# A change to a kernel

A Trainium2 kernel in raw Bass. Each change is traced through the code before it is run; then its result is given, and at the end why.

## The inputs

From the reference program:

~~~python
D_MODEL = 1024
BATCH = 1
SEQ = 256
DEPTH = 2
DEC_BATCH = 8
DEC_SEQ = 4
PAST_LEN = 2048
PAGE_SIZE = 128
MIX_WIDTH = D_MODEL
CONV_WIDTH = MIX_WIDTH // 2
CONV_K = 3
DN_HEADS = 4
DN_HEAD_DIM = (MIX_WIDTH - CONV_WIDTH) // DN_HEADS
DN_WIDTH = DN_HEADS * DN_HEAD_DIM
DN_CONV_K = 4
DN_CHUNK = 64
D_FF = 2816
N_EXPERTS = 8
TOP_K = 2
D_EXPERT = D_FF // 2
N_DENSE = (DEPTH + 1) // 2
N_MOE = DEPTH // 2
DEEPNORM_ALPHA = (2.0 * DEPTH) ** 0.25
DEEPNORM_BETA = (8.0 * DEPTH) ** -0.25
LN_EPS = 1e-5
RMS_EPS = 1e-6
OFF_CB = 0
OFF_CC = OFF_CB + CONV_WIDTH
OFF_CH = OFF_CC + CONV_WIDTH
OFF_QKV = OFF_CH + CONV_WIDTH
OFF_Z = OFF_QKV + 3 * DN_WIDTH
OFF_BETA = OFF_Z + DN_WIDTH
OFF_A = OFF_BETA + DN_HEADS
P_TOTAL = OFF_A + DN_HEADS
kernel_name = 'hymba_conv_gdn_deepnorm_adaln_step'
F32 = jnp.float32
_drawn_inputs = setup_inputs
def setup_inputs(seed: int = 0) -> dict:
    key = jax.random.key(seed)
    ks = jax.random.split(key, 32)
    nrm = jax.random.normal
    d = D_MODEL
    dt = jnp.exp(jax.random.uniform(ks[10], (DEPTH, DN_HEADS), F32, np.log(1e-3), np.log(1e-1)))
    return {
        'x_prompt': nrm(ks[0], (BATCH, SEQ, d), F32),
        'x_sample': nrm(ks[1], (DEC_BATCH, DEC_SEQ, d), F32),
        'state_conv': nrm(ks[2], (DEPTH, DEC_BATCH, CONV_K - 1, CONV_WIDTH), F32),
        'state_dn_conv': nrm(ks[3], (DEPTH, DEC_BATCH, DN_CONV_K - 1, 3 * DN_WIDTH), F32),
        'state_dn': 0.1 * nrm(ks[4], (DEPTH, DEC_BATCH, DN_HEADS, DN_HEAD_DIM, DN_HEAD_DIM), F32),
        'c_prompt': nrm(ks[5], (BATCH, d), F32),
        'c_sample': nrm(ks[6], (DEC_BATCH, d), F32),
        'w_in': nrm(ks[7], (DEPTH, d, P_TOTAL), F32) * d ** -0.5,
        'conv_w': nrm(ks[8], (DEPTH, CONV_K, CONV_WIDTH), F32) * CONV_K ** -0.5,
        'dn_conv_w': nrm(ks[9], (DEPTH, DN_CONV_K, 3 * DN_WIDTH), F32) * DN_CONV_K ** -0.5,
        'a_log': jnp.log(jax.random.uniform(ks[11], (DEPTH, DN_HEADS), F32, 1.0, 16.0)),
        'dt_bias': dt + jnp.log(-jnp.expm1(-dt)),
        'dn_norm_w': 1.0 + 0.02 * nrm(ks[12], (DEPTH, DN_HEAD_DIM), F32),
        'w_out': nrm(ks[13], (DEPTH, MIX_WIDTH, d), F32) * MIX_WIDTH ** -0.5 * DEEPNORM_BETA,
        'w_ada': nrm(ks[14], (DEPTH, d, 6 * d), F32) * d ** -0.5 * 0.2,
        'b_ada': 0.02 * nrm(ks[15], (DEPTH, 6 * d), F32),
        'ln_g': 1.0 + 0.02 * nrm(ks[16], (DEPTH, 2, d), F32),
        'ln_b': 0.02 * nrm(ks[17], (DEPTH, 2, d), F32),
        'w_ff_gate': nrm(ks[18], (N_DENSE, d, D_FF), F32) * d ** -0.5,
        'w_ff_up': nrm(ks[19], (N_DENSE, d, D_FF), F32) * d ** -0.5,
        'w_ff_down': nrm(ks[20], (N_DENSE, D_FF, d), F32) * D_FF ** -0.5 * DEEPNORM_BETA,
        'w_router': nrm(ks[21], (N_MOE, d, N_EXPERTS), F32) * d ** -0.5,
        'b_router': 0.01 * nrm(ks[22], (N_MOE, N_EXPERTS), F32),
        'w_exp_gate': nrm(ks[23], (N_MOE, N_EXPERTS, d, D_EXPERT), F32) * d ** -0.5,
        'w_exp_up': nrm(ks[24], (N_MOE, N_EXPERTS, d, D_EXPERT), F32) * d ** -0.5,
        'w_exp_down': nrm(ks[25], (N_MOE, N_EXPERTS, D_EXPERT, d), F32) * D_EXPERT ** -0.5 * DEEPNORM_BETA,
    }
def setup_inputs(seed=0):
    import zlib
    import numpy as np
    out = dict(_drawn_inputs(seed))
    spreads = {}
    factors = {'dn_norm_w': 7.359, 'b_router': 4.078}
    for name, (base, spread) in spreads.items():
        noise = np.random.default_rng([zlib.crc32(name.encode()), seed]).standard_normal(out[name].shape)
        drawn = base * np.exp(spread * noise) if base else spread * noise
        out[name] = jnp.asarray(drawn.astype(out[name].dtype))
    for name, factor in factors.items():
        out[name] = (out[name] * factor).astype(out[name].dtype)
    return out
~~~

## The kernel

This version passes the check below. Parts that the changes do not touch are left out, as marked.

~~~python
from contextlib import ExitStack
import concourse.bass as bass
from concourse import mybir
F32 = mybir.dt.float32
F32R = mybir.dt.float32r
ALU = mybir.AluOpType
ACT = mybir.ActivationFunctionType
AX_X = mybir.AxisListType.X
P = 128
D = 1024
KT = D // P
NP_ = 256
# ... lines 13 to 36 left out
NU = 9
DEC = 8
C1U = [1, 3, 5, 7, 8]
BLK = 2048
RAW = 6
SPLIT = 2
W_IN = [('k', 8), ('k', 9), ('q', 6), ('q', 7), ('v', 10), ('v', 11),
        ('z', 12), ('z', 13), ('c', 2), ('h', 4), ('c', 3), ('h', 5), ('b', 0), ('b', 1)]
ADA_CB = 6 * D // 512
# ... lines 46 to 52 stand in the diff
XDB = D // 256
XB = XUP + 2 * XDB
XRAW = 8
XSPLIT = 4
TT = 96
NTT = N // TT
# ... lines 59 to 63 left out
SPREAD = []
for _r in range(DENSE, NE):
    SLOT_OFF[_r] = sum(w_ for _, _, w_ in SLOTS)
    _rest = CAPS[_r] - P
    assert _rest <= P // 2
# ... lines 69 to 78 left out
NSLOT = sum(w_ for _, _, w_ in SLOTS)
TILES = {r: [i for i, t in enumerate(SLOTS) if t[0] == r] for r in range(DENSE, NE)}
# ... lines 81 to 103 left out
def columns(i, w_):
    step = 512 // SPREAD[i]
    return [(a, min(a + step, w_)) for a in range(0, w_, step)]
# ... lines 107 to 110 left out
    n_ = SLOTS[i][2]
# ... lines 112 to 119 left out
XG = x_blocks()
NX = len(XG)
XFIRST = [next(g for g, t in enumerate(XG) if t[0] == r) for r in range(NE)]
REST = [g for g, t in enumerate(XG) if t[0] >= DENSE and len(TILES[t[0]]) > 1]
# ... lines 124 to 130 left out
def steps_of():
# ... lines 132 to 136 left out
    def more_ada(n=1):
        for _ in range(n):
# ... lines 139 to 150 left out
    for l in range(DEPTH):
# ... lines 152 to 159 left out
        fill = [(m, t) for m in range(6, 14) for t in range(2)]
        def filler(n=1):
            for _ in range(n):
# ... lines 163 to 165 left out
        def solve(k, lev):
            s.append((k, l, lev, 'A'))
            s.append((k, l, lev, 'B'))
            if lev == 2:
                s.append((k, l, lev, 'C'))
        def one(*names):
            for name in names:
                s.append((name, l))
# ... lines 174 to 211 left out
        solve('X', 2)
        cv('v', 0)
        tile(l, 5, 0)
        solve('Y', 2)
        cv('v', 1)
        tile(l, 5, 1)
        solve('X', 4)
        one('gi')
        more_ada()
        solve('Y', 4)
# ... lines 222 to 225 left out
        solve('X', 8)
        one('qd')
        filler()
        solve('Y', 8)
        s.append(('st_out', l, 0))
        more_ada()
        solve('X', 16)
        s.append(('st_out', l, 1))
        filler()
        solve('Y', 16)
# ... lines 236 to 238 left out
        solve('X', 32)
        one('v8')
        filler()
        solve('Y', 32)
        more_ada()
        solve('X', 64)
        filler()
        solve('Y', 64)
# ... lines 247 to 289 left out
        if l == 0:
# ... lines 291 to 294 left out
            assert not ada
# ... lines 296 to 299 left out
    assert not ada and not last
# ... lines 301 to 306 left out
def banks_of(step):
    k = step[0]
    one = lambda *b: {x: 1 for x in b}
# ... lines 310 to 313 left out
    if k == 'ada':
        return one(4) if ada_ends(*step[1:]) else {}
# ... lines 316 to 321 left out
    if k in ('pt', 'wo'):
        return one(step[3])
# ... lines 324 to 332 left out
        return one(2, 3, 6)
    if k == 'tokv':
        return one(7, 2, 3)
    if k == 'att':
        return one(6, 7, 2)
    if k == 'kk':
# ... lines 339 to 346 stand in the diff
        return one(2, 3, 6)
    if k == 'c0':
        return one(7, 2, 3)
    if k == 'c1':
        return one(6, 3)
    if k == 'c2':
# ... lines 353 to 367 left out
        elif s[0] in ('pt', 'wo') and s[3] == 0:
# ... lines 369 to 403 left out
        LOADS += [('lo', _m + _b) for _b in range(FFN_BLOCKS)]
    for _b, _k in banks_of(_s).items():
        _f[_b] += _k
def slot_freed(slot):
    kind, v = LOADS[max(x for x in range(len(LOADS)) if x % RAW == slot)]
    if kind == 'lo':
# ... lines 410 to 415 stand in the diff
    return [(e, slice(64 * e, 64 * e + 32), slice(64 * e + 32, 64 * e + 64)) for e in range(2)]
def rep(ap, at, n):
    a = ap.unsqueeze(at)
    shape = list(a.shape)
    shape[at] = n
    return a.broadcast_to(shape)
def program(nc, ins, outs, steps=None):
    steps = STEPS if steps is None else steps
    with ExitStack() as ctx:
# ... lines 425 to 431 left out
        bank = [ctx.enter_context(nc.psum_tensor(f"bank{i}", [P, 512], F32)) for i in range(8)]
        full = [S(f"bank_full{i}") for i in range(8)]
        read = [S(f"bank_read{i}") for i in range(8)]
# ... lines 435 to 459 left out
        lev = {s: sb(f"lev{s}", [P, P]) for s in [1] + LEVELS}
# ... lines 461 to 466 left out
        par = sb("par", [P, 2, 2, NU])
# ... lines 468 to 474 left out
        base = nc.sbuf_base
        base = (base + 63) // 64 * 64
        limit = nc.sbuf_usable_end
        def at(name, off, shape, dt=F32):
            n = 1
            for x in shape[1:]:
                n *= x
            assert base + 4 * (off + n) <= limit, (name, base + 4 * (off + n) - limit)
            return nc.alloc_sbuf_tensor_at(name, shape, dt, offset=base + 4 * off)
        U = P * NU
# ... lines 485 to 489 left out
        T_O = o; o += U
        TT_O = o; o += U
        ATT_O = o; o += U
        KD_O = o; o += U
        VB_O = o; o += U
# ... lines 495 to 503 left out
        SD = at("SD", EXT_O, [P, NSEQ, H, P])
        QKV = at("QKV", QKV_O, [P, QT, N])
        M = nc.alloc_sbuf_tensor_at("M", [P, NU, P], F32, offset=uh_at)
        MT = nc.alloc_sbuf_tensor_at("MT", [P, NU, P], F32, offset=uh_at + 4 * U)
        V = at("V", QKV_O + 2 * U, [P, NU, P])
        OT = at("OT", QKV_O, [P, H, N])
# ... lines 510 to 518 stand in the diff
        NSC = at("NSC", QKV_O + 2 * U, [2 * 9, CT * P])
        ATT = at("ATT", ATT_O, [P, NU, P])
        RB = at("RB", ATT_O, [P, H, N])
        SIN = nc.alloc_sbuf_tensor_at("SIN", [3 * NSEQ, QT * P + CW], F32, offset=hi_at + 4 * BLK)
        SQQ = nc.alloc_sbuf_tensor_at("SQQ", [P, H, N], F32, offset=hi_at + 4 * BLK)
        KD = at("KD", KD_O, [P, NU, P])
        SQ = at("SQ", KD_O, [P, H, N])
        VB = at("VB", VB_O, [P, NU, P])
        GU = at("GU", VB_O, [P, NU, P])
# ... lines 528 to 536 left out
        X = nc.alloc_sbuf_tensor_at("X", [P, NU, P], F32, offset=hi_at)
        SQO = at("SQO", CB_O, [P, H, N])
        EG = at("EG", EG_O, [P, 5, P])
        CTM = nc.alloc_sbuf_tensor_at("CTM", [P, 2, N], F32, offset=hi_at + 4 * U)
        YTM = at("YTM", R_O, [P, CE])
        WIH = nc.alloc_sbuf_tensor_at("WIH", [P, KT, N], F32R, offset=uh_at)
        WIL = at("WIL", T_O, [P, KT, N], F32R)
# ... lines 544 to 552 left out
        XSQ = at("XSQ", TT_O, [P, KT, N])
        LNM = at("LNM", TT_O + KT * N, [P, N])
        LNR = at("LNR", TT_O + KT * N + N, [P, N])
        WTM = at("WTM", TT_O + KT * N + 2 * N, [P, 2, NS])
        UAB = at("UAB", TT_O + KT * N + 2 * N + 2 * NS, [P, 2, KT, 1 + NSEQ])
        XAB = at("XAB", TT_O + KT * N + 2 * N + 2 * NS + 2 * KT * (1 + NSEQ), [P, 2, KT])
# ... lines 559 to 565 left out
        def at_m(name, off, shape, dt=F32):
# ... lines 567 to 569 left out
            assert mask_at + 4 * (off + n) <= limit, (name, mask_at + 4 * (off + n) - limit)
# ... lines 571 to 633 left out
        def turned(r, ci):
# ... lines 635 to 637 left out
            for f in range(0, CHUNK[ci], 2):
                n_f = min(2, CHUNK[ci] - f)
                out.append((slice(4 * ci + f, 4 * ci + f + n_f), slice(0, w_),
                            bank[b0 + f // 2][:, 0:n_f * w_].rearrange("p (f w) -> p f w", f=n_f)))
            return out
        def x_lo(dve, g):
# ... lines 644 to 646 left out
            dve.tensor_tensor(lo_x[g % XRAW][:, 0:XG[g][2] * XG[g][3]], x_raw(g),
                              hi_x[g % XSPLIT][:, 0:XG[g][2] * XG[g][3]].bitcast(F32),
                              ALU.subtract).then_inc(S("x_lo_made"), 1)
        def walk(fn):
            fills = [0] * 8
            for i, s in enumerate(steps):
# ... lines 653 to 662 left out
        def _(sp):
# ... lines 664 to 676 left out
            def step(s, i, base):
# ... lines 678 to 752 left out
                elif k == 'moe':
                    wg, wu, wd = ins['w_exp_gate'], ins['w_exp_up'], ins['w_exp_down']
                    for g, (r, b, kk, w_) in enumerate(XG):
# ... lines 756 to 782 left out
            walk(step)
        @block.gpsimd
        def _(pool):
# ... lines 786 to 817 left out
            for s in [1] + LEVELS:
                v = lev[s][:, :].rearrange("p (b h j) -> p b h j", h=2, j=s)
# ... lines 820 to 844 left out
            for l in range(DEPTH):
                pool.wait_ge(S("vx_made"), l + 1)
                for q in range(2):
                    s4 = slice(4 * q, 4 * q + 4)
                    for h in range(H):
                        dec = EG[:, 4, h * NS:h * NS + NS].rearrange("p (s t) -> p s t", t=NT)[:, s4, NT - 1]
                        op = pool.tensor_tensor(SD[:, s4, h, :], SD[:, s4, h, :], rep(dec, 2, P), ALU.mult)
# ... lines 852 to 857 left out
        def _(pe):
            def fill(base, b, nth=1):
                if base[b] + nth - 1 > 0:
                    pe.wait_ge(read[b], base[b] + nth - 1)
# ... lines 862 to 873 left out
            def x_tiles(b, t, g, xh, xl, start=True, stop=True):
                _, _, kk, w_ = XG[g]
# ... lines 876 to 881 left out
            def slot_tiles(out, g, xh, xl, start, stop):
                _, _, kk, w_ = XG[g]
# ... lines 884 to 890 left out
            def rest_block(g):
# ... lines 892 to 921 left out
                for k in range(kk):
                    for q, (c0, c1) in enumerate(columns(i, w_)):
# ... lines 924 to 950 left out
            def step(s, i, base):
# ... lines 952 to 1090 left out
                elif k == 'sp':
                    pe.wait_ge(S("o_norm" if s[2] == 'o' else "norm_made"), l + 1 if s[2] == 'o' else 2 * l + 1 + (s[2] == 'q'))
                    src = RBO if s[2] == 'o' else RB
                    for h, b in enumerate((2, 3, 6, 7)):
# ... lines 1095 to 1097 left out
                elif k == 'gc':
                    pe.wait_ge(S("g_made"), l + 1)
                    fill(base, 2)
                    g = small[:, 64:64 + NU]
# ... lines 1102 to 1115 left out
                elif k == 'tokk' or k == 'tokv':
# ... lines 1117 to 1121 left out
                    for q, b in enumerate((2, 3, 6) if k == 'tokk' else (7, 2, 3)):
                        fill(base, b)
                        for x, u in enumerate([4 * q + y for y in range(4)] if q < 2 else [8]):
                            src = KV8[:, 0 if k == 'tokk' else 1, :] if u == DEC else \
# ... lines 1126 to 1128 left out
                elif k == 'att' or k == 'kk':
# ... lines 1130 to 1133 left out
                    for q, b in enumerate((6, 7, 2) if k == 'att' else (3, 6, 7)):
                        fill(base, b)
                        for x, u in enumerate([4 * q + y for y in range(4)] if q < 2 else [8]):
                            t0 = 0 if k == 'att' else H
                            if u == DEC:
                                wk, xq = KV8[:, 0, :], QKV[:, t0:t0 + H, NP_:N]
                            else:
                                cols = slice((u % 2) * P, (u % 2) * P + P)
                                wk, xq = QKV[:, H + u // 2, cols], QKV[:, t0 + u // 2, cols]
                            mm = pe.matmul(bank[b][:, x * P:x * P + P], wk, xq, start=True, stop=True)
                        mm.then_inc(full[b], 1)
                elif k == 'mt':
                    pe.wait_ge(S("m_made"), l + 1)
                    for q, b in enumerate((2, 3, 6)):
                        fill(base, b)
# ... lines 1149 to 1163 stand in the diff
                        for x, u in enumerate(us):
                            for to, up, down in corners(s[2]):
                                mm = pe.matmul(bank[GRP[s[3]][to]][down, x * s[2]:x * s[2] + s[2]], MT[up, u, down], Tm[up, u, up],
                                               start=True, stop=True)
                                if x == len(us) - 1:
                                    mm.then_inc(full[GRP[s[3]][to]], 1)
                elif k == 'Y' and s[2] >= 32:
                    us = GRP[s[3]][2]
                    for to in ((0, 1) if s[2] == 32 else (0,)):
                        pe.wait_ge(read[GRP[s[3]][to]], base[GRP[s[3]][to]])
                    for to in ((0, 1) if s[2] == 32 else (1,)):
                        fill(base, GRP[s[3]][to])
                    for x, u in enumerate(us):
                        v = slice(x * s[2], x * s[2] + s[2])
                        for to, up, down in corners(s[2]):
                            b = GRP[s[3]][to if s[2] == 32 else 1]
                            if s[2] == 32:
                                pe.matmul(bank[b][down, v], TTm[down, u, down], X[down, u, up], start=True, stop=True)
                            mm = pe.matmul(bank[b][up, v], X[down, u, up], TTm[down, u, down], start=True, stop=True)
# ... lines 1183 to 1199 stand in the diff
                    fill(base, 2)
                    for h in range(H):
                        mm = pe.matmul(bank[2][:, h * P:h * P + P], R[:, h, :], TTm[:, 2 * h + 1, :], start=True, stop=True)
                    mm.then_inc(full[2], 1)
                    fill(base, 3)
                    pe.matmul(bank[3][:, 0:P], R[:, 4, :], TTm[:, DEC, :], start=True, stop=True).then_inc(full[3], 1)
                    fill(base, 6)
                    for h in range(H):
                        mm = pe.matmul(bank[6][:, h * P:h * P + P], TTm[:, 2 * h, :], VB[:, 2 * h, :], start=True, stop=True)
                    mm.then_inc(full[6], 1)
                elif k == 'c0':
# ... lines 1211 to 1223 left out
                    for x, m_ in enumerate((WM, QM)):
# ... lines 1225 to 1230 left out
                elif k == 'c1':
                    pe.wait_ge(read[2], base[2])
                    fill(base, 6)
                    for h in range(H):
                        pe.matmul(bank[6][:, h * P:h * P + P], TTm[:, 2 * h + 1, :], VB[:, 2 * h + 1, :], start=True, stop=False)
# ... lines 1236 to 1238 left out
                    pe.matmul(bank[3][:, 0:P], TTm[:, DEC, :], VB[:, DEC, :], start=True, stop=True).then_inc(full[3], 1)
                elif k == 'c2':
# ... lines 1241 to 1252 left out
                    pe.matmul(bank[3][:, 0:P], V[:, DEC, :], ATT[:, DEC, :], start=True, stop=False)
                    pe.matmul(bank[3][:, 0:P], WQ[:, 1, :], ident[:, :], start=False, stop=True).then_inc(full[3], 1)
                elif k == 'su':
# ... lines 1256 to 1259 left out
                    for h, b in enumerate((2, 3, 6, 7)):
                        pe.matmul(bank[b][:, :], KD[32 * h:32 * h + 32, DEC, :],
# ... lines 1262 to 1350 left out
                elif k == 'moe':
# ... lines 1352 to 1397 left out
                    for v, u in enumerate(UG_ORDER):
# ... lines 1399 to 1411 left out
                        for x, ut in enumerate((UTH, UTL)):
# ... lines 1413 to 1495 left out
                    def turn_rest(r, ci):
# ... lines 1497 to 1506 left out
                        for j, fs in enumerate(rest_tiles(i, ci)):
# ... lines 1508 to 1511 left out
                    def scatter(r, pair, banks):
                        for x, b in enumerate(banks):
# ... lines 1514 to 1519 left out
                        for i in TILES[r][1:]:
                            w_ = SLOTS[i][2]
                            for x, b in enumerate(banks):
                                d = 2 * pair + x
                                step = 512 // SPREAD[i]
                                q, c = d % 4 * P // step * w_, d // 4 * step + d * P % step
# ... lines 1526 to 1601 left out
                    for h in range(2):
                        pe.wait_ge(S("ysl_made"), halves_of(2 * (NE - DENSE) - 1 + h))
                        for c in range(3):
                            to = bank[Y_BANKS[c, h]][0:Y_ROWS[c], :]
                            v = slice(c * P, c * P + Y_ROWS[c])
# ... lines 1607 to 1609 left out
            walk(step)
        @block.scalar
        def _(act):
            def got(base, b, nth=1):
                act.wait_ge(full[b], base[b] + nth)
# ... lines 1615 to 1644 left out
            def step(s, i, base):
# ... lines 1646 to 1677 left out
                elif k == 'ba':
                    got(base, 7)
                    act.copy(pb[:, 0:N - NS], bank[7][:, 0:NP_])
                    act.copy(pb[:, NP_:NP_ + P].rearrange("p (h t) -> p h t", h=H), rep(bank[7][:, NP_:N], 1, H)).then_inc(read[7], 1)
# ... lines 1682 to 1760 left out
                elif k == 'tokk' or k == 'tokv':
# ... lines 1762 to 1764 left out
                    for q, b in enumerate((2, 3, 6) if k == 'tokk' else (7, 2, 3)):
                        got(base, b)
                        for x, u in enumerate([4 * q + y for y in range(4)] if q < 2 else [8]):
# ... lines 1768 to 1770 left out
                elif k == 'mt':
                    for q, b in enumerate((2, 3, 6)):
                        got(base, b)
                        us = slice(4 * q, 4 * q + 4) if q < 2 else slice(8, 9)
                        w_ = (us.stop - us.start) * P
                        act.copy(MT[:, us, :], bank[b][:, 0:w_]).then_inc(read[b], 1)
# ... lines 1777 to 1849 left out
                elif k == 'moe':
                    act.wait_ge(S("logits_made"), 1)
                    act.copy(pb[:, 0:N], bank[6][:, 0:N]).then_inc(S("logits_copied"), 1)
                    def ut_hi(x):
                        act.wait_ge(S("ut_full"), x + 1)
                        v = slice(x // NTT * 512, x // NTT * 512 + 512)
# ... lines 1856 to 1872 left out
                    for g in range(XFIRST[DENSE]):
# ... lines 1874 to 1896 left out
                        if r == DENSE - 1 and b == XUP + 1:
                            w_ = SLOTS[TILES[DENSE][0]][2]
                            v = slice(SLOTS[TILES[DENSE][0]][1], SLOTS[TILES[DENSE][0]][1] + w_)
                            act.activation(UGH[:, :, 0:w_], UG[:, :, v], ACT.Copy).then_inc(S("ugh_made"), 1)
                    for g in range(XFIRST[DENSE], NX):
# ... lines 1902 to 1911 left out
                        if len(TILES[r]) > 1 and b in (4, 8, 12):
# ... lines 1913 to 1915 left out
                            for j, fs in enumerate(rest_tiles(i, ci)):
# ... lines 1917 to 1945 left out
                        if b == 13 and r + 1 < NE:
                            act.wait_ge(S("x_mm"), XFIRST[r] + SUP)
                            w_ = SLOTS[TILES[r + 1][0]][2]
                            v = slice(SLOTS[TILES[r + 1][0]][1], SLOTS[TILES[r + 1][0]][1] + w_)
# ... lines 1950 to 1956 left out
                        elif b in (16, 17):
                            h = b - 16
                            act.wait_ge(S("x_mm"), g + 1)
                            for t, i in enumerate(TILES[r]):
# ... lines 1961 to 1975 left out
            walk(step)
# ... lines 1977 to 1979 left out
        def _(dve):
# ... lines 1981 to 1986 left out
            def got(base, b, nth=1):
                dve.wait_ge(full[b], base[b] + nth)
# ... lines 1989 to 1991 left out
            def add_scaled(src, d, l, g, tmp):
# ... lines 1993 to 1995 left out
                then(dve.tensor_tensor(tmp.rearrange("p (s t) -> p s t", s=NSEQ),
                                       src[:, NP_:N].rearrange("p (s t) -> p s t", s=NSEQ),
                                       rep(gate[:, 1:], 2, NT), ALU.mult))
                return dve.tensor_tensor(xT[:, d, NP_:N], tmp, xT[:, d, NP_:N], ALU.add)
            def make_u(U, fac, add, q):
                d = slice(2 * q, 2 * q + 2)
                v = U[:, d, NP_:N].rearrange("p k (s t) -> p k s t", s=NSEQ)
                xs = xT[:, d, NP_:N].rearrange("p k (s t) -> p k s t", s=NSEQ)
                dve.tensor_tensor(v, xs, rep(fac[:, d, 1:], 3, NT), ALU.mult).then_inc(S("u_scaled"), 1)
                count_u[0] += 1
                for d_ in (2 * q, 2 * q + 1):
                    dve.tensor_scalar(U[:, d_, 0:NP_], xT[:, d_, 0:NP_], fac[:, d_, 0:1], add[:, d_, 0:1],
                                      ALU.mult, ALU.add)
                dve.wait_ge(S("u_scaled"), count_u[0])
                dve.tensor_tensor(v, v, rep(add[:, d, 1:], 3, NT), ALU.add).then_inc(S("u_made"), 1)
            def u_low(l, q):
                dve.wait_ge(S("uh_made"), QTR * l + q + 1)
                v = slice(2 * q, 2 * q + 2)
                dve.tensor_tensor(UL[:, v, :], U32[:, v, :], UH[:, v, :].bitcast(F32), ALU.subtract).then_inc(S("u_split"), 1)
            def w_low(l, d, x):
                dve.wait_ge(S("w_hi"), KT * l + W_HI.index(d) + 1)
                dve.tensor_tensor(WIL[:, d, :], x, WIH[:, d, :].bitcast(F32), ALU.subtract).then_inc(S("w_split"), 1)
            def low(n, m, r, b):
# ... lines 2019 to 2021 left out
                dve.tensor_tensor(lo[s_][:, 0:cols], raw[:, (n + b) % RAW, 0:cols],
                                  hi[s_][:, 0:cols].bitcast(F32), ALU.subtract).then_inc(S("lo_made"), 1)
# ... lines 2024 to 2028 left out
            def step(s, i, base):
# ... lines 2030 to 2032 left out
                w = lambda j, n_=NU: small[:, j:j + n_]
# ... lines 2034 to 2037 left out
                elif k == 'params':
# ... lines 2039 to 2047 left out
                    then(dve.tensor_tensor(PTM[:, :, :], p4, rep(hm[:, :], 1, 4), ALU.mult))
# ... lines 2049 to 2054 left out
                elif k == 'adaT':
                    c = s[2]
                    got(base, 5)
                    for x in range(2 if paired(l, c) else 4):
# ... lines 2059 to 2064 left out
                        bias = rep(pT[:, 0, l * 48 + d0:l * 48 + d0 + 4], 2, 9)
# ... lines 2066 to 2081 left out
                elif k == 'ba2':
# ... lines 2083 to 2089 left out
                    then(dve.tensor_tensor(t8, tk[:, 2, :, :], rep(hm[:, :], 1, 2), ALU.mult))
# ... lines 2091 to 2094 left out
                elif k == 'gb':
# ... lines 2096 to 2101 left out
                    dve.tensor_tensor(GU[:, 0:8, :], rep(tri[:, :], 1, 8), rep(small[:, 64:72], 2, P), ALU.mult)
                    dve.tensor_scalar(GU[:, 8, :], tri4[:, :], small[:, 72:73], None, ALU.mult).then_inc(S("g_made"), 1)
                elif k in ('pt', 'wo'):
# ... lines 2105 to 2116 left out
                    else:
                        what, blk_ = W_IN[s[2]]
                        if what == 'h':
                            j = (blk_ - 4) * 2 + t
                            got(base, b)
                            for x, (dst, sl) in enumerate(zip(halves(CH[:, j, :], CK - 1), (slice(0, NP_), slice(NP_, N)))):
# ... lines 2123 to 2170 left out
                elif k == 'norm':
                    q0 = 0 if s[2] == 'q' else H
                    for h, b in enumerate((2, 3, 6, 7)):
# ... lines 2174 to 2185 left out
                elif k == 'gs':
# ... lines 2187 to 2189 left out
                    then(dve.tensor_tensor(w(160), w(176), w(144), ALU.subtract))
# ... lines 2191 to 2197 left out
                    for u in range(NU):
                        src = bank[(3, 6, 7)[u // 4]][:, (u % 4) * P:(u % 4) * P + P]
                        dve.tensor_scalar(GS[:, u, :], src, w(144 + u, 1), 0.0, ALU.subtract, ALU.max)
                        op = dve.tensor_scalar(GI[:, u, :], src, w(144 + u, 1), 0.0, ALU.subtract, ALU.min)
# ... lines 2202 to 2205 left out
                elif k == 'gx':
# ... lines 2207 to 2209 left out
                    dve.tensor_tensor(GS[:, 0:8, :], GS[:, 0:8, :], rep(lows[:, :], 1, 8), ALU.mult)
                    then(dve.tensor_tensor(GS[:, 8, :], GS[:, 8, :], lows4[:, :], ALU.mult))
                elif k == 'gi':
                    dve.wait_ge(S("gi_exp"), l + 1)
                    dve.tensor_tensor(GI[:, 0:8, :], GI[:, 0:8, :], rep(tri[:, :], 1, 8), ALU.mult)
# ... lines 2215 to 2225 left out
                elif k == 'tokk':
                    for q, b in enumerate((2, 3, 6)):
                        dve.wait_ge(S("kd_bank"), 3 * l + q + 1)
                        for x, u in enumerate([4 * q + y for y in range(4)] if q < 2 else [8]):
# ... lines 2230 to 2232 left out
                elif k == 'att':
                    for q, b in enumerate((6, 7, 2)):
                        got(base, b)
                        us = slice(4 * q, 4 * q + 4) if q < 2 else slice(8, 9)
                        w_ = (us.stop - us.start) * P
                        dve.tensor_tensor(ATT[:, us, :], bank[b][:, 0:w_].rearrange("p (u t) -> p u t", t=P), GI[:, us, :],
                                          ALU.mult).then_inc(read[b], 1)
                elif k == 'kk':
                    for u in range(NU):
# ... lines 2242 to 2250 left out
                    dve.wait_ge(read[7], base[7] + 1)
                    dve.nop().then_inc(S("m_made"), 1)
                elif k == 'tm':
                    then(dve.tensor_tensor(Tm[:, :, :], M[:, :, :], rep(lev[1][:, :], 1, NU), ALU.mult))
                    then(dve.tensor_tensor(Tm[:, :, :], rep(ident[:, :], 1, NU), Tm[:, :, :], ALU.subtract))
                    dve.wait_ge(read[6], base[6])
# ... lines 2257 to 2262 stand in the diff
                    if s[2] >= 32:
                        for to, up, down in corners(s[2]):
                            b = GRP[s[3]][to]
                            got(base, b)
                            dve.tensor_copy(X[down, us[0]:us[0] + n_, up],
                                            bank[b][down, 0:n_ * s[2]].rearrange("p (u t) -> p u t", u=n_)).then_inc(read[b], 1)
# ... lines 2269 to 2278 stand in the diff
                    if s[2] >= 32:
                        for to, up, down in corners(s[2]):
                            b = GRP[s[3]][to if s[2] == 32 else 1]
                            got(base, b)
                            src = lambda rows: bank[b][rows, 0:n_ * s[2]].rearrange("p (u t) -> p u t", u=n_)
                            if s[2] == 32:
                                v = Tm[down, us[0]:us[0] + n_, up]
                                dve.tensor_tensor(v, v, src(down), ALU.subtract)
                            v = TTm[up, us[0]:us[0] + n_, down]
                            dve.tensor_tensor(v, v, src(up), ALU.subtract).then_inc(read[b], 1)
                        for to, _, _ in corners(s[2]):
# ... lines 2290 to 2301 stand in the diff
                                    bank[6][:, :].rearrange("p (h t) -> p h t", h=H)).then_inc(read[6], 1)
                elif k == 'c0':
                    got(base, 2)
                    dve.tensor_copy(SP[:, :, :], bank[2][:, :].rearrange("p (h t) -> p h t", h=H)).then_inc(read[2], 1)
                    got(base, 3)
                    dve.tensor_copy(WQ[:, :, :], bank[3][:, 0:2 * P].rearrange("p (x j) -> p x j", x=2)).then_inc(read[3], 1)
                elif k == 'c1':
# ... lines 2309 to 2312 left out
                    dve.tensor_tensor(V[:, DEC, :], bank[3][:, 0:P], WQ[:, 0, :], ALU.subtract).then_inc(read[3], 1)
                    dve.wait_ge(read[3], base[3] + 1)
                    dve.tensor_tensor(VX[:, :, :], rep(V[:, DEC, :], 1, NSEQ), rep(mask8[:, :], 2, P),
# ... lines 2316 to 2331 left out
                elif k == 'sa':
                    q = s[2]
                    s4 = slice(4 * q, 4 * q + 4)
                    dve.wait_ge(S("sd_decayed"), 2 * l + q + 1)
                    for h, b in enumerate((2, 3, 6, 7)):
# ... lines 2337 to 2342 left out
                elif k == 'og':
                    nw = pT[:, 1, 64 + l:65 + l]
                    dve.wait_ge(S("o_z"), l + 1)
                    for h, b in enumerate((2, 3, 6, 7)):
# ... lines 2347 to 2353 left out
                elif k == 'lnm':
# ... lines 2355 to 2357 left out
                    for q in range(QTR):
                        v = xT[:, 2 * q:2 * q + 2, :]
                        dve.tensor_tensor(v, v, rep(LNM[:, :], 1, 2), ALU.subtract).then_inc(S("x_centred"), 1)
# ... lines 2361 to 2365 left out
                elif k == 'nu':
# ... lines 2367 to 2373 left out
                    dve.tensor_tensor(UAB[:, 0, :, :], sc_, rep(g_, 2, 1 + NSEQ), ALU.mult)
                    then(dve.tensor_tensor(UAB[:, 1, :, :], sc_, rep(b_, 2, 1 + NSEQ), ALU.mult))
# ... lines 2376 to 2385 left out
                    def scale(q):
                        v = xT[:, 2 * q:2 * q + 2, :]
                        dve.tensor_tensor(v, v, rep(LNR[:, :], 1, 2), ALU.mult).then_inc(S("x_scaled_ln"), 1)
# ... lines 2389 to 2401 left out
                elif k == 'ffn':
                    dve.wait_ge(S("sd_stored"), 16)
                    dve.wait_ge(S("sp_stored"), 16)
                    def finish(r, c):
# ... lines 2406 to 2418 left out
                        dve.tensor_tensor(HL[:, bass.ds(j * 2, 2), :], HF[:, :, :], HH[:, bass.ds(j * 2, 2), :].bitcast(F32),
                                          ALU.subtract).then_inc(S("h_split"), 1)
# ... lines 2421 to 2439 left out
                elif k == 'moe':
# ... lines 2441 to 2447 left out
                    def first_of(src, top, dst):
                        then(dve.tensor_tensor(EQ[:, :, :], src, rep(top, 2, NE), ALU.is_equal))
                        then(dve.tensor_tensor(EQ[:, :, :], EQ[:, :, :], rep(IDX[0:TT, :], 1, NTT), ALU.mult))
                        then(dve.tensor_reduce(red, EQ[:, :, :], AX_X, ALU.max))
                        then(dve.tensor_tensor(dst[:, :, :], EQ[:, :, :], rep(red, 2, NE), ALU.is_equal))
                    first_of(lg, top, SEL)
                    dve.tensor_tensor(PR[:, :, :], lg, rep(top, 2, NE), ALU.subtract).then_inc(S("logits_shifted"), 1)
# ... lines 2455 to 2459 left out
                    def ut_lo(x):
                        dve.wait_ge(S("uth_made"), x + 1)
                        v = slice(x // NTT * 512, x // NTT * 512 + 512)
                        dve.tensor_tensor(UTL[:, x % NTT, v], bank[x][0:TT, :], UTH[:, x % NTT, v].bitcast(F32),
                                          ALU.subtract).then_inc(S("utl_made"), 1)
# ... lines 2465 to 2469 left out
                    then(dve.tensor_tensor(RNX[:, :, :], rep(KEY[:, :], 1, NE), rep(KEY[:, :], 2, NE), ALU.is_le))
                    then(dve.tensor_reduce(NLE[:, :], RNX[:, :, :], AX_X, ALU.add))
                    then(dve.tensor_tensor(RNK[:, :, :], rep(NLE[:, :], 1, NE), rep(idx, 2, NE), ALU.is_equal))
                    then(dve.tensor_tensor(POSM[:, :, :], bank[6][0:TT, 4 * NE:7 * NE].rearrange("p (c j) -> p c j", c=NTT),
                                           SEL[:, :, :], ALU.mult))
                    rank_of = rep(RNK[:, :, :], 1, NTT)
                    then(dve.tensor_tensor(PP[:, :, :, :], rank_of, rep(POSM[:, :, :], 2, NE), ALU.mult))
                    then(dve.tensor_reduce(POSR[:, :, :], PP[:, :, :, :], AX_X, ALU.add))
                    def onehot(r):
                        dve.tensor_tensor(OH[:, :, SLOT_OFF[r]:SLOT_OFF[r] + CAPS[r]], rep(IOTA[:, 0:CAPS[r]], 1, NTT),
                                          rep(POSR[:, :, r], 2, CAPS[r]), ALU.is_equal).then_inc(S("onehot_made"), 1)
                    assert SLOT_OFF[DENSE + 2] >= UG_CUT[1]
# ... lines 2482 to 2487 left out
                    then(dve.tensor_tensor(RNX[:, :, :], RNK[:, :, :], rep(idx, 1, NE), ALU.mult))
# ... lines 2489 to 2494 left out
                    def gates():
# ... lines 2496 to 2499 left out
                        then(dve.tensor_tensor(PR[:, :, :], PR[:, :, :], rep(top, 2, NE), ALU.mult))
                        then(dve.tensor_tensor(PP[:, :, :, :], rank_of, rep(PR[:, :, :], 2, NE), ALU.mult))
                        then(dve.tensor_reduce(GATR[:, :, :], PP[:, :, :, :], AX_X, ALU.add))
                        for c in range(NTT):
                            op = dve.tensor_tensor(DG[:, :, c, :], rep(ident[0:TT, 0:TT], 1, DENSE),
                                                   rep(GATR[:, c, 0:DENSE], 2, TT), ALU.mult)
# ... lines 2506 to 2519 left out
                    for g in range(XFIRST[DENSE]):
# ... lines 2521 to 2525 left out
                        if b < XUP and b % 2 == 1:
# ... lines 2527 to 2536 left out
                            dve.tensor_tensor(XHL[:, 2 * j:2 * j + n_t, :], XHF[:, 0:n_t, :],
                                              XHH[:, 2 * j:2 * j + n_t, :].bitcast(F32), ALU.subtract).then_inc(S("xh_split"), 1)
# ... lines 2539 to 2549 left out
                        if r == DENSE - 1 and b == XUP + 2:
                            dve.wait_ge(S("ugh_made"), 1)
                            w_ = SLOTS[TILES[DENSE][0]][2]
                            v = slice(SLOTS[TILES[DENSE][0]][1], SLOTS[TILES[DENSE][0]][1] + w_)
                            dve.tensor_tensor(UGL[:, :, 0:w_], UG[:, :, v],
                                              UGH[:, :, 0:w_].bitcast(F32), ALU.subtract).then_inc(S("ugl_made"), 1)
# ... lines 2556 to 2563 left out
                    def add_slots(n_, pair, banks):
                        dve.wait_ge(S("sc_full"), n_ + 1)
                        for x, b in enumerate(banks):
                            op = add_scaled(bank[b], 2 * pair + x, l, 5, YTM2[:, x, :])
                        op.then_inc(S("sc_read"), 1)
                    for g in range(XFIRST[DENSE], NX):
# ... lines 2570 to 2593 left out
                        if b in (6, 10, 14):
                            ci = (b - 6) // 4
                            dve.wait_ge(S("slot_hh_made"), 3 * rs + ci + 1)
                            for v, w_, src in turned(r, ci):
                                op = dve.tensor_tensor(HLX[:, v, w_], src, HHX[:, v, w_].bitcast(F32), ALU.subtract)
                            op.then_inc(S("slot_hl_made"), 1)
                        if b == 14 and r + 1 < NE:
                            dve.wait_ge(S("ugh_made"), rs + 2)
                            w_ = SLOTS[TILES[r + 1][0]][2]
                            v = slice(SLOTS[TILES[r + 1][0]][1], SLOTS[TILES[r + 1][0]][1] + w_)
                            dve.tensor_tensor(UGL[:, :, 0:w_], UG[:, :, v], UGH[:, :, 0:w_].bitcast(F32),
                                              ALU.subtract).then_inc(S("ugl_made"), 1)
                        if r == NE - 1 and b in (16, 17):
                            h = b - 16
                            n_, v = CAPS[r], slice(512 * h, 512 * h + 512)
# ... lines 2609 to 2615 left out
                            dve.tensor_tensor(YSL[0:n_, 0, v], yf, YSH[0:n_, 0, v].bitcast(F32),
                                              ALU.subtract).then_inc(S("ysl_made"), 1)
                        elif b in (16, 17):
                            h = b - 16
                            dve.wait_ge(S("ysh_made"), 2 * rs + h + 1)
                            for t, i in enumerate(TILES[r]):
                                n_, c = SLOTS[i][2] * SPREAD[i], 512 // SPREAD[i]
                                v = slice(c * h, c * h + c)
                                dve.scalar_tensor_tensor(YSL[0:n_, t, v], bank[(4 if h else 6) + t][0:n_, 0:c],
                                                         GSL[0:n_, i:i + 1], YSH[0:n_, t, v].bitcast(F32),
                                                         ALU.mult, ALU.subtract).then_inc(S("ysl_made"), 1)
# ... lines 2627 to 2629 left out
                    for c in range(3):
                        rows = Y_ROWS[c]
                        dve.wait_ge(S("y_made"), c + 1)
                        for h in range(2):
                            v = slice(512 * h, 512 * h + 512)
                            op = dve.scalar_tensor_tensor(ZO[0:rows, c, v], bank[Y_BANKS[c, h]][0:rows, :], MV[0:rows, c, 0:1],
                                                          GLB[0:rows, 0, v], ALU.subtract, ALU.mult)
# ... lines 2637 to 2640 left out
            walk(step)
# ... lines 2642 to 2646 left out
def kernel(**inputs):
# ... lines 2648 to 2657 left out
    for i, shape in enumerate(_OUTS):
# ... lines 2659 to 2662 left out
~~~

## The check

Each version is built for the chip and then run in the instruction-level simulator with its race detector on. The run must end, and the outputs must be finite and agree with the reference within bounds. A version can fail by a data race, a semaphore race, a deadlock, NaN or inf, wrong values, a read of memory that it has not written, or a refusal by the build. The simulator fills memory that was never written with NaN and refuses most reads of bytes that still belong to an earlier tile.

## Change 1, to the kernel above

~~~diff
--- before.py
+++ after.py
@@ -46,7 +46,7 @@
 LEVELS = [2, 4, 8, 16, 32, 64]
 W_HI = [0, 1, 2, 4, 5, 6, 7, 3]
 W_LOW = [0, 1, 4, 5, 6, 7, 2, 3]
-GRP = {'A': (2, 3, [0, 1, 2, 3]), 'B': (6, 7, [4, 5, 6, 7]), 'C': (2, 3, [8])}
+GRP = {'A': (2, 3, [0, 1, 2, 3]), 'B': (6, 7, [4, 5, 6, 7])}
 XCB = -(-DX // 256)
 XUP = 2 * XCB
 XD_K = [6, XT - 6]
@@ -339,8 +339,10 @@
         return one(3, 6, 7)
     if k == 'mt':
         return one(2, 3, 6)
+    if k in 'XY' and step[3] == 'C':
+        return one(5)
     if k == 'X':
-        return one(*GRP[step[3]][:2 if step[2] == 32 else 1])
+        return one(*GRP[step[3]][:1 if step[2] == 64 else 2])
     if k == 'Y':
         return one(*(GRP[step[3]][:2] if step[2] < 64 else GRP[step[3]][1:2]))
     if k == 'wt':
@@ -410,6 +412,8 @@
         return lo_of(v)
     return ("bank_full1", v) if kind == 'tile' else ("ada_used", v + 1)
 M_END = FFN_BLOCKS
+def diagonal(grp):
+    return [(GRP[grp][y], slice(32 * g, 32 * g + 32)) for y, g in enumerate((0, 1) if grp == 'A' else (2, 3))]
 def corners(s):
     if s == 64:
         return [(0, slice(0, 64), slice(64, 128))]
@@ -510,9 +514,10 @@
         RBO = at("RBO", QKV_O + U, [P, H, N])
         CH = at("CH", CH_O, [P, CT, CE])
         Z = at("Z", Z_O, [P, H, N])
-        Tm = at("Tm", T_O, [P, NU, P])
+        assert TT_O == T_O + U
+        Tboth = at("Tboth", T_O, [P, 2, NU, P])
+        Tm, TTm = Tboth[:, 0, :, :], Tboth[:, 1, :, :]
         GS = nc.alloc_sbuf_tensor_at("GS", [P, NU, P], F32, offset=lo_at)
-        TTm = at("TTm", TT_O, [P, NU, P])
         GI = nc.alloc_sbuf_tensor_at("GI", [P, NU, P], F32, offset=lo_at + 4 * BLK)
         U32 = at("U32", T_O, [P, KT, N])
         NST = nc.alloc_sbuf_tensor_at("NST", [3 * 9, QT * P], F32, offset=hi_at + 4 * BLK)
@@ -1149,15 +1154,24 @@
                         for x, u in enumerate([4 * q + y for y in range(4)] if q < 2 else [8]):
                             mm = pe.transpose(bank[b][:, x * P:x * P + P], M[:, u, :], ident[:, :])
                         mm.then_inc(full[b], 1)
+                elif k == 'X' and s[3] == 'C':
+                    fill(base, 5)
+                    pe.matmul(bank[5][:, 0:P], MT[:, DEC, :], Tm[:, DEC, :], start=True, stop=True).then_inc(full[5], 1)
+                elif k == 'Y' and s[3] == 'C':
+                    fill(base, 5)
+                    pe.matmul(bank[5][:, 0:P], X[:, DEC, :], TTm[:, DEC, :], start=True, stop=True).then_inc(full[5], 1)
                 elif k == 'X':
                     b, _, us = GRP[s[3]]
                     if s[2] == 2:
                         pe.wait_ge(S("t_made"), l + 1)
                     fill(base, b)
                     if s[2] < 32:
-                        for x, u in enumerate(us):
-                            mm = pe.matmul(bank[b][:, x * P:x * P + P], MT[:, u, :], Tm[:, u, :], start=True, stop=True)
-                        mm.then_inc(full[b], 1)
+                        fill(base, GRP[s[3]][1])
+                        for u in range(DEC):
+                            for b, v in diagonal(s[3]):
+                                mm = pe.matmul(bank[b][v, 32 * u:32 * u + 32], MT[v, u, v], Tm[v, u, v], start=True, stop=True)
+                                if u == DEC - 1:
+                                    mm.then_inc(full[b], 1)
                     else:
                         if s[2] == 32:
                             fill(base, GRP[s[3]][1])
@@ -1183,17 +1197,14 @@
                             if x == len(us) - 1:
                                 mm.then_inc(full[b], 1)
                 elif k == 'Y':
-                    b, bt, us = GRP[s[3]]
-                    pe.wait_ge(read[b], base[b])
-                    if s[2] < 64:
+                    for b, _ in diagonal(s[3]):
                         fill(base, b)
-                        for x, u in enumerate(us):
-                            mm = pe.matmul(bank[b][:, x * P:x * P + P], TTm[:, u, :], X[:, u, :], start=True, stop=True)
-                        mm.then_inc(full[b], 1)
-                    fill(base, bt)
-                    for x, u in enumerate(us):
-                        mm = pe.matmul(bank[bt][:, x * P:x * P + P], X[:, u, :], TTm[:, u, :], start=True, stop=True)
-                    mm.then_inc(full[bt], 1)
+                    for u in range(DEC):
+                        for b, v in diagonal(s[3]):
+                            pe.matmul(bank[b][v, 32 * u:32 * u + 32], TTm[v, u, v], X[v, u, v], start=True, stop=True)
+                            mm = pe.matmul(bank[b][v, 32 * (DEC + u):32 * (DEC + u) + 32], X[v, u, v], TTm[v, u, v], start=True, stop=True)
+                            if u == DEC - 1:
+                                mm.then_inc(full[b], 1)
                 elif k == 'wt':
                     for b in (3, 7):
                         pe.wait_ge(read[b], base[b])
@@ -2257,6 +2268,28 @@
                     then(dve.tensor_tensor(TTm[:, :, :], MT[:, :, :], rep(lev1T[:, :], 1, NU), ALU.mult))
                     dve.tensor_tensor(TTm[:, :, :], rep(ident[:, :], 1, NU), TTm[:, :, :], ALU.subtract).then_inc(S("t_made"), 1)
                     dve.wait_ge(S("t_made"), l + 1)
+                elif k == 'X' and s[3] == 'C':
+                    got(base, 5)
+                    dve.tensor_tensor(X[:, DEC, :], bank[5][:, 0:P], lev[2][:, :], ALU.mult).then_inc(read[5], 1)
+                elif k == 'Y' and s[3] == 'C':
+                    got(base, 5)
+                    dve.tensor_tensor(TTm[:, DEC, :], TTm[:, DEC, :], bank[5][:, 0:P], ALU.subtract).then_inc(read[5], 1)
+                    dve.wait_ge(read[5], base[5] + 1)
+                elif k == 'X' and s[2] < 32:
+                    for b, v in diagonal(s[3]):
+                        got(base, b)
+                        dve.tensor_tensor(X[v, 0:DEC, v], bank[b][v, 0:32 * DEC].rearrange("p (u t) -> p u t", u=DEC),
+                                          rep(lev[s[2]][v, v], 1, DEC), ALU.mult).then_inc(read[b], 1)
+                    for b, _ in diagonal(s[3]):
+                        dve.wait_ge(read[b], base[b] + 1)
+                elif k == 'Y' and s[2] < 32:
+                    for b, v in diagonal(s[3]):
+                        got(base, b)
+                        both = Tboth[v, :, 0:DEC, v]
+                        dve.tensor_tensor(both, both, bank[b][v, :].rearrange("p (x u t) -> p x u t", x=2, u=DEC),
+                                          ALU.subtract).then_inc(read[b], 1)
+                    for b, _ in diagonal(s[3]):
+                        dve.wait_ge(read[b], base[b] + 1)
                 elif k == 'X':
                     b, _, us = GRP[s[3]]
                     n_ = len(us)
@@ -2269,10 +2302,6 @@
                         for to, _, _ in corners(s[2]):
                             dve.wait_ge(read[GRP[s[3]][to]], base[GRP[s[3]][to]] + 1)
                         return
-                    got(base, b)
-                    dve.tensor_tensor(X[:, us[0]:us[0] + n_, :], bank[b][:, 0:n_ * P].rearrange("p (u t) -> p u t", t=P),
-                                      rep(lev[s[2]][:, :], 1, n_), ALU.mult).then_inc(read[b], 1)
-                    dve.wait_ge(read[b], base[b] + 1)
                 elif k == 'Y':
                     b, bt, us = GRP[s[3]]
                     n_ = len(us)
@@ -2290,12 +2319,6 @@
                             b = GRP[s[3]][to if s[2] == 32 else 1]
                             dve.wait_ge(read[b], base[b] + 1)
                         return
-                    for t_, bb in ((Tm, b), (TTm, bt)):
-                        got(base, bb)
-                        v = t_[:, us[0]:us[0] + n_, :]
-                        dve.tensor_tensor(v, v, bank[bb][:, 0:n_ * P].rearrange("p (u t) -> p u t", t=P),
-                                          ALU.subtract).then_inc(read[bb], 1)
-                    dve.wait_ge(read[bt], base[bt] + 1)
                 elif k == 'wt':
                     got(base, 6)
                     dve.tensor_copy(V[:, 0:8, :].rearrange("p (h c) t -> p h c t", c=2)[:, :, 0, :],
~~~

### Trace

1. The hunks in order:
   - `GRP` loses 'C'.
   - `banks_of` gives C steps bank 5. X takes both banks of its group below level 64.
   - `diagonal` maps A to banks 2, 3 with quadrants 0, 1, and B to banks 6, 7 with quadrants 2, 3.
   - `Tboth` [P, 2, NU, P] replaces the separate Tm and TTm at T_O and TT_O.
   - PE X and Y below level 32 become 32x32 matmuls over all eight units. C gets its own branches in bank 5.
   - DVE X and Y get matching branches, and the old ones are removed.

2. Layout. `T_O = o; o += U` followed by `TT_O = o` satisfies the assert. `Tboth[:, 0]` covers the old Tm bytes and `Tboth[:, 1]` the old TTm bytes. The total size is unchanged. 'tm' writes every element of both before `t_made`.

3. Do the small products give the same mathematics? For levels 2 to 16, a pair of blocks spans at most 32 rows. T is still block diagonal at size s, and the mask lev[s] stays inside a 32x32 diagonal block. X[v,v] = M[v,v] T[v,v] is therefore exact. Y writes T X into columns 0:256 and X^T TTm into 256:512. For u=0 these are 0:32 and 256:288. For u=3 they are 96:128 and 352:384. For u=7 they are 224:256 and 480:512. The view `(x u t)` with x=2, u=8, t=32 reads them back in that order. Values agree.

4. Legality. Each diagonal matmul has K=M=32 and starts at 0, 32, 64 or 96. The passing level-32 code already writes rows 96:128, and `su` reads K rows at `32 * h`. Bank 2 is written only by row tile 0 and bank 3 only by row tile 1, with 6 and 7 likewise. The row-tile collision in the Trainium skill's PSUM page therefore does not arise. All groups are start and stop together, so cleared bits lose no partial sum. The DVE operand `both` has three free dimensions, as PP does in the MoE part. It has one PSUM input and one SBUF input, both starting in the same quadrant. Legal.

5. Counts. X A at level 16: full[2] and full[3] each rise once at `u == DEC - 1`, and read[2] and read[3] each rise once; `banks_of` gives `[:2]`. X at 64 gives `[:1]`, one bank, as its `corners` has one entry. Y at 32 takes two banks and Y at 64 the second only, unchanged. C steps give bank 5 one full and one read each. The bases balance.

6. Unit 8. X C reads MT and Tm after `t_made`, already waited for by X A. DVE writes X[:, 8, :] and raises read[5]. Y C has `fill(base, 5)`, whose base includes that increment, so X is complete before PE reads it. Y C no longer updates Tm[:, 8]. The visible consumers, 'wt' and 'c1', use TTm[:, DEC]. C exists only at level 2, so no later X reads the stale Tm. An earlier adaT use of bank 5 is covered by the same fill, if its elided bank entry matches its `got(base, 5)`.

7. Within the diagonal levels, does one group read what the other writes? Y A waits by `fill` for read[2] and read[3] of X A, then touches quadrants 0, 1. Y B does the same with 6, 7 and quadrants 2, 3. X at the next level refills the same two banks, after that group's own Tboth update. No cross read. X[v, u, v] is always written before being read. In the other direction, DVE overwrites an X block only after `got` on a later full of the same bank, so PE has finished reading it. Closed.

8. Transition from level 16 to level 32. The group meaning changes: through level 16, A is quadrants 0, 1 of all eight units; from level 32 on, A is units 0 to 3 with all quadrants. `corners(32)` gives e=0 with up 0:32, down 32:64, and e=1 with up 64:96, down 96:128. X 32 A reads `Tm[up, u, up]`, so for e=1 it reads Tm[64:96, 0..3, 64:96]. That is quadrant 2, whose last writer is DVE in Y 16 B, the operation ending in `then_inc(read[6], 1)`.

9. Which PE wait covers it? X 32 A executes `fill(base, b)` with b=2 and `fill(base, GRP[s[3]][1])` with bank 3. These require the read[2] and read[3] increments of Y 16 A. DVE raises both before it starts Y 16 B. The PE branch for X is printed in full and holds no wait on read[6]. Before the change the same fills were enough, since Y 16 A updated all of units 0 to 3.

10. Could PE have waited on bank 6 for another reason? Y 16 B on PE has `fill(base, 6)`, but that covers X 16 B's evacuation, before the DVE update in question. The DVE update itself waits for full[6] of Y 16 B, so PE has already passed that step. A step between `solve('Y', 16)` and `solve('X', 32)` that fills bank 6, or refills 2 or 3 after a later DVE read, would order it. Those steps are in lines 236 to 238, which are left out. No printed line supplies the wait.

11. Concrete schedule: DVE finishes the Y 16 A subtraction for bank 3 and read[3] reaches its base. PE issues X 32 A for u=0, e=1 while DVE is still at the bank 6 subtraction over Tboth[64:96, :, 0:8, 64:96]. PE reads and DVE writes the same SBUF bytes with nothing ordering them. MT is not rewritten, so only Tm is exposed.

12. Do other level-32 accesses share this? X 32 B fills banks 6 and 7, hence follows Y 16 B, and Y 16 A precedes it on DVE with its waits. Y 32 A reads TTm in quadrants 1 and 3, but waits for DVE's X 32 A evacuation, which DVE performs after the waits closing Y 16 B. X 64 and Y 64 keep unit groups on both sides. Those close.

13. Weighing. Arithmetic, counts, operands and bank 5 hold. The one open place is X 32 A reading Tm quadrant 2 with waits on banks 2 and 3 only, after the regrouping moved its writer to banks 6 and 7. A race on Tm is forecast, tempered by the unseen steps before level 32.

Verdict before the run: it fails with a data race (chance of passing: 42 in 100).

### Result

The version failed with a data race.

~~~text
RaceCondition: Single-core race (core 0)
WRITE(Tboth_60) without proper synchronization with prior op READ(Tboth_60) which is PE instruction #714, but this WRITE is only synchronized with PE instructions through #698.
Prior Instruction I-2165 :  PE Matmult out=[dt.float32@bank3_set+49152:[[512, 32], [1, 32]]] in=[dt.float32@Tboth_60_set+147520:[[2304, 32], [1, 32]], dt.float32@MT_54_set+73824:[[1152, 32], [1, 32]]] start_tensor_calc=True stop_tensor_calc=True tile_size=(32, 32) tile_position=(64, 96) 
Current Instruction I-12133 : DVE TensorTensor wait:S[bank_full6]>=17 out=[dt.float32@Tboth_60_set+147520:[[2304, 32], [1152, 2], [128, 8], [1, 32]]] in=[dt.float32@Tboth_60_set+147520:[[2304, 32], [1152, 2], [128, 8], [1, 32]], dt.float32@bank6_set+32768:[[512, 32], [1, 512]]] op=AluOpType.subtract  update:S[bank_read6]++1
~~~

## Trying a fix

Steps 8 to 11 found this. PE #714 writes bank3 at partition 96 (49152 / 512) from Tboth_60 at partition 64, column 64, unit 0. The DVE write at 147520 is Y 16 B with bank6. X 32 A has to wait for that step's read[6].

~~~diff
--- before.py
+++ after.py
@@ -1175,4 +1175,5 @@
                     else:
                         if s[2] == 32:
+                            pe.wait_ge(read[6], base[6])
                             fill(base, GRP[s[3]][1])
                         for x, u in enumerate(us):
~~~

At X 32 A, base[6] counts the Y 16 B fill, so PE waits until DVE has updated Tm quadrant 2. The A product with up at 64:96 reads no other B quadrant. X 32 B already fills bank 6. No count moves, and DVE finishes Y 16 B without needing X 32 A, so no cycle appears. Left-out bank 5 users, the unseen steps before level 32 and values remain the risk. Chance of passing: 85 in 100.

The patched version passed the check.

The run confirms that PE's wait on `read[6]` removes the reported race and that nothing else fails; the patched version was not run on a chip. The patch cures the fault and keeps the change whole. It gives up the overlap of X 32 A with the bank 6 update: the e=0 products wait too, though they read only quadrant 0 of Tm. For X 32 B the wait repeats `fill(base, b)`.

## Why change 1 failed

The rule is in the message and in the Trainium skill's overview: engines run in parallel and are ordered only by semaphores. The earlier kernel was protected because Y 16 A updated every quadrant of units 0 to 3, the units that X 32 A reads. The added wait is on the increment of the writing instruction itself. Without it a chip could feed a stale Tm block to the matmul (not run).

The trace in hindsight. The forecast was right, and for the true cause. Steps 8, 9 and 11 decided it, and they hold: the regrouping from quadrants to units at level 32, the fills of banks 2 and 3 only, and the exact block.

Step 10 left the verdict open on the steps between `solve('Y', 16)` and `solve('X', 32)`, which are left out. The result settles that none of them orders the pair. The patched version settles, for the checker, the doubts closed in steps 3 to 7 about values, counts, bank 5 and operands. No second fault showed.

To carry over. When a loop's work is regrouped from units to quadrants while the next phase keeps the old grouping, check at the boundary that the reader is ordered after the last write of every group that wrote the blocks it reads. The fills of the banks that it refills may not give that order. A wait on the writing group's semaphore gives it, and so does a wait on something that the writing engine does after that write has completed, as in step 12 for Y 32 A.
